# A change to a kernel

A Trainium2 kernel in Tile. Each change is traced through the code before it is run; then its result is given, and at the end why.

## The inputs

From the reference program:

~~~python
D_MODEL = 1024
BATCH = 1
SEQ = 1024
DEPTH = 1
MIX_WIDTH = D_MODEL
CONV_WIDTH = MIX_WIDTH // 2
CONV_GROUPS = 8
CONV_K = 3
RET_WIDTH = MIX_WIDTH - CONV_WIDTH
RET_HEADS = 4
RET_HEAD_DIM = RET_WIDTH // RET_HEADS
RET_CHUNK = 128
ROPE_BASE = 10000.0
D_FF = 4 * D_MODEL
NORM_EPS = 1e-6
IN_COLS = 3 * CONV_WIDTH + 4 * RET_WIDTH
kernel_name = "hymba_conv_retention_hybrid"
_drawn_inputs = setup_inputs
def setup_inputs(seed: int = 0) -> dict:
    key = jax.random.key(seed)
    ks = jax.random.split(key, 11)
    f32 = jnp.float32
    x = jax.random.normal(ks[0], (BATCH, SEQ, D_MODEL), f32)
    norm1_g = 1.0 + 0.05 * jax.random.normal(ks[1], (D_MODEL,), f32)
    w_in = jax.random.normal(ks[2], (D_MODEL, IN_COLS), f32) * D_MODEL ** -0.5
    conv_w = jax.random.normal(ks[3], (CONV_K, CONV_WIDTH), f32) * CONV_K ** -0.5
    conv_norm_g = 1.0 + 0.05 * jax.random.normal(ks[4], (CONV_WIDTH,), f32)
    ret_norm_g = 1.0 + 0.05 * jax.random.normal(ks[5], (RET_WIDTH,), f32)
    w_out = jax.random.normal(ks[6], (MIX_WIDTH, D_MODEL), f32) * MIX_WIDTH ** -0.5
    norm2_g = 1.0 + 0.05 * jax.random.normal(ks[7], (D_MODEL,), f32)
    w_up = jax.random.normal(ks[8], (D_MODEL, D_FF), f32) * D_MODEL ** -0.5
    w_down = jax.random.normal(ks[9], (D_FF, D_MODEL), f32) * D_FF ** -0.5
    final_norm_g = 1.0 + 0.05 * jax.random.normal(ks[10], (D_MODEL,), f32)
    return {"x": x, "norm1_g": norm1_g, "w_in": w_in, "conv_w": conv_w,
            "conv_norm_g": conv_norm_g, "ret_norm_g": ret_norm_g, "w_out": w_out,
            "norm2_g": norm2_g, "w_up": w_up, "w_down": w_down,
            "final_norm_g": final_norm_g}
def setup_inputs(seed=0):
    import zlib
    import numpy as np
    out = dict(_drawn_inputs(seed))
    spreads = {}
    factors = {'ret_norm_g': 3.195, 'conv_norm_g': 2.812}
    for name, (base, spread) in spreads.items():
        noise = np.random.default_rng([zlib.crc32(name.encode()), seed]).standard_normal(out[name].shape)
        drawn = base * np.exp(spread * noise) if base else spread * noise
        out[name] = __import__('jax').numpy.asarray(drawn.astype(out[name].dtype))
    for name, factor in factors.items():
        out[name] = (out[name] * factor).astype(out[name].dtype)
    return out
~~~

## The kernel

This version passes the check below.

~~~python
from contextlib import ExitStack
import numpy as np
import concourse.bass as bass
import concourse.tile as tile
from concourse import mybir
from concourse.masks import make_identity
from concourse._compat import with_exitstack
F32 = mybir.dt.float32
F32R = mybir.dt.float32r
AF = mybir.ActivationFunctionType
ALU = mybir.AluOpType
PSUM = bass.MemoryType.PSUM
P = 128
D = 1024
T = 1024
H = 512
KT = D // P
FF = 4096
NH = 4
NC_ = T // P
NBLK = FF // D
EPS = 1e-6
G1, G2, GF, CW, CG, RG = 0, 8, 16, 24, 36, 40
NSMALL = 44
IN_ORDER = [12, 13, 16, 17, 14, 15, 18, 19] + list(range(12)) + [20, 21, 22, 23]
@with_exitstack
def hybrid_layer(
    ctx: ExitStack,
    tc: tile.TileContext,
    xT: bass.AP,
    w_in: bass.AP,
    w_v: bass.AP,
    w_out: bass.AP,
    w_up: bass.AP,
    w_down: bass.AP,
    small: bass.AP,
    rope: bass.AP,
    decay: bass.AP,
    zeta: bass.AP,
    outT: bass.AP,
):
    nc = tc.nc
    act, dve, pool = nc.scalar, nc.vector, nc.gpsimd
    gammas = [1.0 - 2.0 ** (-5.0 - h) for h in range(NH)]
    cp = ctx.enter_context(tc.tile_pool(name="cp", bufs=1))
    big = ctx.enter_context(tc.tile_pool(name="big", bufs=40))
    wp = ctx.enter_context(tc.tile_pool(name="wp", bufs=2))
    tp = ctx.enter_context(tc.tile_pool(name="tp", bufs=5))
    pm = ctx.enter_context(tc.tile_pool(name="pm", bufs=4, space=PSUM))
    pr = ctx.enter_context(tc.tile_pool(name="pr", bufs=4, space=PSUM))
    mixer = ctx.enter_context(ExitStack())
    xp = mixer.enter_context(tc.tile_pool(name="xp", bufs=1))
    ctx.enter_context(tc.manual_schedule())
    n_ = [0]
    def nm(s):
        n_[0] += 1
        return f"{s}{n_[0]}"
    def unit(dt=F32, s="u"):
        return big.tile([P, T], dt, tag="u", name=nm(s))
    def tmp():
        return tp.tile([P, H], F32, tag="t", name=nm("t"))
    def whole(tag):
        return cp.tile([P, T], F32, tag=tag, name=nm(tag))
    def bank(pool_=None):
        return (pool_ or pm).tile([P, H], F32, tag="b", name=nm("b"))
    def f32(ap):
        return ap.bitcast(F32)
    hs = [slice(0, H), slice(H, T)]
    sm = cp.tile([P, NSMALL], F32, name="sm")
    nc.sync.dma_start(sm, small)
    xt = [unit(s="xt") for _ in range(KT)]
    wv = [unit(s="wv") for _ in range(KT // 2)]
    for k in range(KT):
        nc.sync.dma_start(xt[k][:, hs[0]], xT[k * P : (k + 1) * P, hs[0]])
        nc.sync.dma_start(wv[k // 2][:, hs[k % 2]], w_v[k * P : (k + 1) * P, :])
    for k in range(KT):
        nc.sync.dma_start(xt[k][:, hs[1]], xT[k * P : (k + 1) * P, hs[1]])
    stream = [w_in[f] for f in IN_ORDER] + [w_out[i] for i in range(KT)]
    for b in range(NBLK):
        stream += [w_up[b * KT + f] for f in range(KT)]
        stream += [w_down[b, i] for i in range(KT)]
    raws, parts = [], []
    def fetch_w():
        if stream:
            raw = wp.tile([P, KT, P], F32, tag="wr", name=nm("wr"))
            nc.sync.dma_start(raw, stream.pop(0))
            raws.append(raw)
    def split_w(raw, hi, lo):
        for c in (slice(0, 4), slice(4, 8)):
            act.copy(hi[:, c, :], raw[:, c, :])
            dve.tensor_sub(lo[:, c, :], raw[:, c, :], f32(hi[:, c, :]))
    def prepare_w():
        if raws:
            if len(stream) + len(raws) < KT - 1:
                hi = unit(F32R, "wdh").rearrange("p (a b) -> p a b", b=P)
                lo = unit(F32R, "wdl").rearrange("p (a b) -> p a b", b=P)
            else:
                hi = wp.tile([P, KT, P], F32R, tag="wh", name=nm("wh"))
                lo = wp.tile([P, KT, P], F32R, tag="wl", name=nm("wl"))
            split_w(raws.pop(0), hi, lo)
            parts.append((hi, lo))
            fetch_w()
    fetch_w()
    fetch_w()
    ones = cp.tile([P, P], F32, name="ones")
    dve.memset(ones, 1.0)
    onesr = cp.tile([P, P], F32R, name="onesr")
    dve.tensor_copy(onesr, ones)
    eps = cp.tile([P, 1], F32, name="eps")
    dve.memset(eps, EPS)
    blk = xp.tile([P, P], F32, name="blk")
    dve.memset(blk, 0.0)
    dve.memset(blk[0:64, 0:64], 1.0)
    dve.memset(blk[64:128, 64:128], 1.0)
    blkr = xp.tile([P, P], F32R, name="blkr")
    dve.tensor_copy(blkr, blk)
    ident = xp.tile([P, P], F32, name="ident")
    make_identity(nc, ident)
    def split_scaled(src, g, sl, hi, lo):
        act.activation(hi[:, sl], src[:, sl], AF.Copy, scale=g)
        dve.scalar_tensor_tensor(
            lo[:, sl], src[:, sl], g, f32(hi[:, sl]), ALU.mult, ALU.subtract
        )
    def add_square(ssq, src, sl, first):
        if first:
            act.square(ssq[:, sl], src[:, sl])
        else:
            t = tmp()
            n = sl.stop - sl.start
            act.square(t[:, :n], src[:, sl])
            pool.tensor_add(ssq[:, sl], ssq[:, sl], t[:, :n])
    uh = [unit(F32R, "uh") for _ in range(KT)]
    ul = [unit(F32R, "ul") for _ in range(KT)]
    vh = [unit(F32R, "vh") for _ in range(KT // 2)]
    vl = [unit(F32R, "vl") for _ in range(KT // 2)]
    ssq = whole("ssq")
    R = whole("R")
    for half, sl in enumerate(hs):
        for k in range(KT):
            split_scaled(xt[k], sm[:, G1 + k : G1 + k + 1], sl, uh[k], ul[k])
            if half == 0:
                vs = hs[k % 2]
                act.copy(vh[k // 2][:, vs], wv[k // 2][:, vs])
                dve.tensor_sub(vl[k // 2][:, vs], wv[k // 2][:, vs], f32(vh[k // 2][:, vs]))
            add_square(ssq, xt[k], sl, k == 0)
    prepare_w()
    dec = xp.tile([P, NH, P], F32, name="dec")
    nc.sync.dma_start(dec, decay)
    zxt = xp.tile([P, NH], F32, name="zxt")
    nc.sync.dma_start(zxt, zeta)
    ropes = [unit(s="rope") for _ in range(6)]
    for i, t in enumerate(ropes):
        nc.sync.dma_start(t, rope[i])
    def rnorm_tokens(ssq_, sl, R, pool_=pr):
        n = sl.stop - sl.start
        b = bank(pool_)
        nc.tensor.matmul(b[:, :n], ones, ssq_[:, sl], start=True, stop=True)
        t = tmp()
        act.activation(t[:, :n], b[:, :n], AF.Sqrt, bias=eps, scale=1.0 / D)
        dve.reciprocal(R[:, sl], t[:, :n])
    v = [unit(s="v") for _ in range(NC_ // 2)]
    rtok = cp.tile([P, NC_], F32, name="rtok")
    zr = xp.tile([P, NH, NC_], F32, name="zr")
    for half in range(2):
        vb = [bank(pr if half else pm) for _ in range(4)]
        for k in range(KT):
            vs = hs[k % 2]
            for a, b in ((uh, vh), (uh, vl), (ul, vh)):
                for i in range(4):
                    tsl = slice((half * 4 + i) * P, (half * 4 + i + 1) * P)
                    nc.tensor.matmul(
                        vb[i],
                        a[k][:, tsl],
                        b[k // 2][:, vs],
                        start=(k == 0 and a is uh and b is vh),
                        stop=(k == KT - 1 and a is ul),
                    )
            if half == 1 and k == 3:
                for sl in hs:
                    rnorm_tokens(ssq, sl, R, pm)
                for i in (0, 1, 4, 5, 2, 3):
                    pool.tensor_mul(ropes[i], ropes[i], R)
                for c, sl in ((0, hs[0]), (4, hs[1])):
                    t = tmp().rearrange("p (a b) -> p a b", b=P)
                    dve.tensor_mul(
                        t,
                        R[:, sl].rearrange("p (a b) -> p a b", b=P),
                        ident[:, None, :].to_broadcast([P, 4, P]),
                    )
                    dve.reduce_sum(rtok[:, c : c + 4], t, axis=mybir.AxisListType.X)
                for h in range(NH):
                    dve.tensor_scalar_mul(zr[:, h, :], rtok, zxt[:, h : h + 1])
        for i in range(4):
            c = half * 4 + i
            act.copy(v[c // 2][:, hs[c % 2]], vb[i])
    prepare_w()
    def project(w, rh, rl, segs=hs, korder=range(KT), mid={}):
        hi, lo = w
        out = [bank() for _ in segs]
        ks = list(korder)
        for n, k in enumerate(ks):
            if n in mid:
                mid[n]()
            for j, (a, r) in enumerate(((hi, rh), (hi, rl), (lo, rh))):
                for b, sl in zip(out, segs):
                    nc.tensor.matmul(
                        b[:, : sl.stop - sl.start],
                        a[:, k, :],
                        r[k][:, sl],
                        start=(n == 0 and j == 0),
                        stop=(n == len(ks) - 1 and j == 2),
                    )
        return out
    y_h = [None] * KT
    y_l = [None] * KT
    asked, begun, ending, y_ends = [], [], [], []
    def begin():
        while asked and 2 * len(begun) + len(ending) < 4:
            y, w, inv_n, done = asked.pop(0)
            sq = tmp()
            sh, slo = (xp.tile([P, H], F32R, tag="s", name=nm("s"), bufs=4) for _ in range(2))
            act.square(sq, y)
            act.copy(sh, sq)
            dve.tensor_sub(slo, sq, f32(sh))
            begun.append((w, sh, slo, inv_n, done))
    def sums():
        for w, sh, slo, inv_n, done in begun:
            b = bank(pr)
            nc.tensor.matmul(b, w, sh, start=True, stop=False)
            nc.tensor.matmul(b, w, slo, start=False, stop=True)
            rt = xp.tile([P, H], F32, tag="s", name=nm("r"), bufs=4)
            act.activation(rt, b, AF.Sqrt, bias=eps, scale=inv_n)
            ending.append((rt, done))
        begun.clear()
    def end():
        for rt, done in ending:
            dve.reciprocal(rt, rt)
        for rt, done in ending:
            done(rt)
        end_y()
        ending.clear()
    def put_y(idx, sl, yn):
        act.copy(y_h[idx][:, sl], yn)
        y_ends.append((y_l[idx][:, sl], yn, y_h[idx][:, sl]))
    def end_y():
        for lo, yn, hi in y_ends:
            dve.tensor_sub(lo, yn, f32(hi))
        y_ends.clear()
    def new_y(idx):
        if y_h[idx] is None:
            y_h[idx], y_l[idx] = unit(F32R, "yh"), unit(F32R, "yl")
    steps = []
    def step():
        while steps:
            try:
                next(steps[0])
                break
            except StopIteration:
                steps.pop(0)
    def tile_in(evac, more=False):
        z = project(parts.pop(0), uh, ul, mid={4: step, 7: sums} if more else {7: sums})
        prepare_w()
        evac(z)
        step()
        begin()
        end()
    def rot_tiles(ct, st):
        ac, as_ = unit(s="ac"), unit(s="as")
        def evac_a(A):
            for half, sl in enumerate(hs):
                dve.tensor_mul(ac[:, sl], A[half], ct[:, sl])
                dve.tensor_mul(as_[:, sl], A[half], st[:, sl])
        tile_in(evac_a, True)
        q = [unit(s="q") for _ in range(2)]
        def evac(B):
            for half, sl in enumerate(hs):
                t2, t3 = tmp(), tmp()
                dve.tensor_mul(t2, B[half], st[:, sl])
                dve.tensor_mul(t3, B[half], ct[:, sl])
                lo_, up_ = slice(0, 64), slice(64, 128)
                pool.tensor_sub(q[0][lo_, sl], ac[lo_, sl], t2[lo_])
                dve.tensor_sub(q[1][lo_, sl], ac[up_, sl], t2[up_])
                dve.tensor_add(q[0][up_, sl], t3[lo_], as_[lo_, sl])
                pool.tensor_add(q[1][up_, sl], t3[up_], as_[up_, sl])
        tile_in(evac, True)
        return q
    o_n = {}
    def gate_tile(h):
        g = unit(s="g")
        def evac(z):
            new_y(4 + h)
            t = [tmp(), tmp()]
            for half, sl in enumerate(hs):
                dve.tensor_mul(t[half], z[half], R[:, sl])
                act.activation(g[:, sl], t[half], AF.Silu)
            for half, sl in enumerate(hs):
                dve.scalar_tensor_tensor(
                    t[half], g[:, sl], sm[:, RG + h : RG + h + 1], o_n[h][:, sl],
                    ALU.mult, ALU.mult,
                )
                put_y(4 + h, sl, t[half])
            end_y()
        tile_in(evac)
    def retention(p, q, k):
        h0 = 2 * p
        S = None
        pend = None
        o = [unit(s="o") for _ in range(2)]
        for c in range(NC_ + 1):
            new = None
            if c < NC_:
                sl = slice(c * P, (c + 1) * P)
                bs = bank(pr)
                for j in range(2):
                    nc.tensor.matmul(
                        bs[:, j * P : (j + 1) * P], k[j][:, sl], q[j][:, sl], start=True, stop=True
                    )
                kz = None
                if c < NC_ - 1:
                    bt = bank(pr)
                    for j in range(2):
                        nc.tensor.transpose(bt[:, j * P : (j + 1) * P], k[j][:, sl], ident)
                sc = xp.tile([P, 2 * P], F32, tag="h", name=nm("h"), bufs=4)
                dve.scalar_tensor_tensor(
                    sc, bs[:, : 2 * P], rtok[:, c : c + 1],
                    dec[:, h0 : h0 + 2, :].rearrange("p a b -> p (a b)"), ALU.mult, ALU.mult,
                )
                if c < NC_ - 1:
                    kz = xp.tile([P, 2 * P], F32, tag="h", name=nm("h"), bufs=4)
                    for j in range(2):
                        act.activation(
                            kz[:, j * P : (j + 1) * P],
                            bt[:, j * P : (j + 1) * P],
                            AF.Copy,
                            scale=zr[:, h0 + j, c : c + 1],
                        )
                new = (c, sc, kz)
            if pend is not None:
                pc, sc, kz = pend
                psl = slice(pc * P, (pc + 1) * P)
                vt = v[pc // 2]
                v0 = (pc % 2) * H + h0 * P
                bo = bank(pr)
                for j in range(2):
                    js = slice(j * P, (j + 1) * P)
                    vj = vt[:, v0 + j * P : v0 + (j + 1) * P]
                    nc.tensor.matmul(bo[:, js], vj, sc[:, js], start=True, stop=(S is None))
                    if S is not None:
                        nc.tensor.matmul(bo[:, js], S[:, js], q[j][:, psl], start=False, stop=True)
                if kz is not None:
                    bk = bank(pr)
                    for j in range(2):
                        js = slice(j * P, (j + 1) * P)
                        vj = vt[:, v0 + j * P : v0 + (j + 1) * P]
                        nc.tensor.matmul(bk[:, js], kz[:, js], vj, start=True, stop=True)
                for j in range(2):
                    act.copy(o[j][:, psl], bo[:, j * P : (j + 1) * P])
                if kz is not None:
                    Sn = xp.tile([P, 2 * P], F32, tag="S", name=nm("S"), bufs=2)
                    if S is None:
                        dve.tensor_copy(Sn, bk[:, : 2 * P])
                    else:
                        for j in range(2):
                            js = slice(j * P, (j + 1) * P)
                            dve.scalar_tensor_tensor(
                                Sn[:, js], S[:, js], gammas[h0 + j] ** P, bk[:, js], ALU.mult, ALU.add
                            )
                    S = Sn
                if pc % 4 == 3:
                    half = pc // 4
                    for j in range(2):
                        def done(rt, j=j, half=half):
                            pool.tensor_mul(o[j][:, hs[half]], o[j][:, hs[half]], rt)
                            o_n[h0 + j] = o[j]
                        asked.append((o[j][:, hs[half]], onesr, 1.0 / P, done))
            pend = new
            yield
    def conv_tiles(i):
        a, cv = unit(s="a"), unit(s="cv")
        w = [sm[:, CW + 3 * i + j : CW + 3 * i + j + 1] for j in range(3)]
        def evac_c(z):
            for half, sl in enumerate(hs):
                dve.tensor_mul(a[:, sl], z[half], R[:, sl])
        def evac_h(z):
            for half, sl in enumerate(hs):
                t = tmp()
                dve.tensor_mul(t, z[half], R[:, sl])
                pool.tensor_mul(a[:, sl], a[:, sl], t)
            for sl in hs:
                act.activation(cv[:, sl], a[:, sl], AF.Copy, scale=w[2])
                for j in (1, 2):
                    to = slice(max(sl.start, j), sl.stop)
                    dve.scalar_tensor_tensor(
                        cv[:, to], a[:, to.start - j : to.stop - j], w[2 - j], cv[:, to],
                        ALU.mult, ALU.add,
                    )
        def evac_b(z):
            new_y(i)
            for half, sl in enumerate(hs):
                t = tmp()
                dve.tensor_mul(t, z[half], R[:, sl])
                pool.tensor_mul(a[:, sl], t, cv[:, sl])
                def done(rt, sl=sl):
                    yn = tmp()
                    dve.scalar_tensor_tensor(
                        yn, a[:, sl], sm[:, CG + i : CG + i + 1], rt, ALU.mult, ALU.mult
                    )
                    put_y(i, sl, yn)
                asked.append((a[:, sl], blkr, 1.0 / 64, done))
        for evac in (evac_c, evac_h, evac_b):
            tile_in(evac)
    q0 = rot_tiles(ropes[0], ropes[1])
    k0 = rot_tiles(ropes[4], ropes[5])
    steps.append(retention(0, q0, k0))
    q1 = rot_tiles(ropes[2], ropes[3])
    k1 = rot_tiles(ropes[4], ropes[5])
    steps.append(retention(1, q1, k1))
    for i in range(4):
        conv_tiles(i)
    for h in range(NH):
        gate_tile(h)
    assert not (steps and next(steps[0], 1) is None) and not asked and not begun
    x2 = [unit(s="x2") for _ in range(KT)]
    for i in range(KT):
        nc.sync.dma_start(x2[i], xT[i * P : (i + 1) * P, :])
    u2h = [unit(F32R, "u2h") for _ in range(KT)]
    u2l = [unit(F32R, "u2l") for _ in range(KT)]
    ssq2 = whole("ssq")
    for i in range(KT):
        z = project(parts.pop(0), y_h, y_l)
        for half, sl in enumerate(hs):
            dve.tensor_add(x2[i][:, sl], x2[i][:, sl], z[half])
            split_scaled(x2[i], sm[:, G2 + i : G2 + i + 1], sl, u2h[i], u2l[i])
            add_square(ssq2, x2[i], sl, i == 0)
        prepare_w()
    R2 = whole("R")
    mixer.close()
    def second_norm():
        for sl in hs:
            rnorm_tokens(ssq2, sl, R2)
    for b in range(NBLK):
        hh, hl = [], []
        for f in range(KT):
            z = project(parts.pop(0), u2h, u2l, mid={6: second_norm} if b == 0 and f == 0 else {})
            prepare_w()
            th, tl = unit(F32R, "hh"), unit(F32R, "hl")
            for half, sl in enumerate(hs):
                a = tmp()
                act.activation(a, z[half], AF.Relu)
                pool.tensor_mul(a, a, R2[:, sl])
                s = tmp()
                act.square(s, a)
                dve.tensor_copy(th[:, sl], s)
                dve.tensor_sub(tl[:, sl], s, f32(th[:, sl]))
            hh.append(th)
            hl.append(tl)
        if b < NBLK - 1:
            for i in range(KT):
                z = project(parts.pop(0), hh, hl)
                for half, sl in enumerate(hs):
                    dve.tensor_add(x2[i][:, sl], x2[i][:, sl], z[half])
                prepare_w()
    wd = []
    R3, ssq3 = whole("R"), whole("ssq")
    def finish(sl):
        rnorm_tokens(ssq3, sl, R3)
        for i in range(KT):
            dve.scalar_tensor_tensor(
                x2[i][:, sl], x2[i][:, sl], sm[:, GF + i : GF + i + 1], R3[:, sl],
                ALU.mult, ALU.mult,
            )
            nc.sync.dma_start(outT[i * P : (i + 1) * P, sl], x2[i][:, sl])
    last = None
    for sl in (slice(0, 512), slice(512, 768), slice(768, 1024)):
        n = sl.stop - sl.start
        for i in range(KT):
            if len(wd) == i:
                wd.append(parts.pop(0))
            z = project(wd[i], hh, hl, segs=[sl])[0]
            dve.tensor_add(x2[i][:, sl], x2[i][:, sl], z[:, :n])
            add_square(ssq3, x2[i], sl, i == 0)
            prepare_w()
            if i == 1 and last:
                finish(last)
        last = sl
    finish(last)
def _constants():
    half = P // 2
    inv = np.float32(1) / (10000.0 ** (np.arange(half) / half)).astype(np.float32)
    ang = (np.arange(T, dtype=np.float32)[None, :] * inv[:, None]).astype(np.float64)
    cos, sin = (np.tile(f(ang), (2, 1)) for f in (np.cos, np.sin))
    lg = np.log(1.0 - 2.0 ** (-5.0 - np.arange(NH)))
    i = np.arange(P)
    xi = np.exp(lg[:, None] * (np.arange(T) % P + 1.0)[None])
    xi = [np.repeat(xi[2 * p : 2 * p + 2], half, axis=0) for p in range(2)]
    rope = np.stack([cos * xi[0], sin * xi[0], cos * xi[1], sin * xi[1], cos, sin])
    scale = P**-0.5
    decay = np.where(
        (i[None, :] >= i[:, None])[:, None, :],
        np.exp(lg[None, :] * (-1.0 - i)[:, None])[:, :, None] * scale,
        0.0,
    )
    zeta = np.exp(lg[None, :] * (P - 1.0 - i)[:, None]) * scale
    return [np.ascontiguousarray(a, np.float32) for a in (rope, decay, zeta)]
def kernel(x, norm1_g, w_in, conv_w, conv_norm_g, ret_norm_g, w_out, norm2_g, w_up, w_down,
           final_norm_g):
    import concourse.bacc as bacc
    from concourse.bass_utils import run_bass_kernel_spmd
    def arr(a):
        return np.asarray(a)
    def cols(a, n):
        return arr(a).reshape(n, P).T
    def tiles(w, order):
        w = arr(w)
        return np.stack([w[:, o].reshape(-1, P, P).transpose(1, 0, 2) for o in order])
    wi = arr(w_in)
    r = np.arange(P)
    order = []
    for i in range(4):
        order += [H + i * P + r, 2 * H + i * P + r, i * P + r]
    half = np.arange(64)
    for base in (3 * H, 4 * H):
        for p in range(2):
            for part in range(2):
                order.append(
                    np.concatenate([base + (2 * p + j) * P + part * 64 + half for j in range(2)])
                )
    for i in range(4):
        order.append(6 * H + i * P + r)
    full = [i * P + r for i in range(KT)]
    wd = arr(w_down)
    small = np.concatenate(
        [
            cols(norm1_g, 8),
            cols(norm2_g, 8),
            cols(final_norm_g, 8),
            arr(conv_w).reshape(3, 4, P).transpose(2, 1, 0).reshape(P, 12),
            cols(conv_norm_g, 4),
            cols(ret_norm_g, 4),
        ],
        axis=1,
    )
    rope, decay, zeta = _constants()
    arrays = {
        "xT": arr(x)[0].T,
        "w_in_t": tiles(wi, order),
        "w_v": wi[:, 5 * H : 6 * H],
        "w_out_t": tiles(w_out, full),
        "w_up_t": tiles(w_up, [i * P + r for i in range(FF // P)]),
        "w_down_t": np.stack([tiles(wd[b * D : (b + 1) * D], full) for b in range(FF // D)]),
        "small": small,
        "rope": rope,
        "decay": decay,
        "zeta": zeta,
    }
    arrays = {k: np.ascontiguousarray(a) for k, a in arrays.items()}
    nc = bacc.Bacc(
        "TRN2", target_bir_lowering=False, num_devices=1, dynamic_dma_scratch_size=1024
    )
    args = [
        nc.dram_tensor(k, a.shape, mybir.dt.from_np(a.dtype), kind="ExternalInput").ap()
        for k, a in arrays.items()
    ]
    args.append(nc.dram_tensor("outT", (D, T), F32, kind="ExternalOutput").ap())
    with tile.TileContext(nc) as tc:
        hybrid_layer(tc, *args)
    res = run_bass_kernel_spmd(nc, [arrays], core_ids=[0])
    return np.ascontiguousarray(res.results[0]["outT"].T)[None]
~~~

## The check

Each version is built for the chip and then run in the instruction-level simulator with its race detector on. The run must end, and the outputs must be finite and agree with the reference within bounds. A version can fail by a data race, a semaphore race, a deadlock, NaN or inf, wrong values, a read of memory that it has not written, or a refusal by the build. The simulator fills memory that was never written with NaN and refuses most reads of bytes that still belong to an earlier tile. Tile gives a tile its slot at its first write; tiles of one tag take their slots in the order in which the code first writes them, while other ready work may be reordered; a deadlock over slots is found when the kernel is built. The race detector takes semaphore waits and drains, with what follows from them, as order. Queue order serves between TensorE's matmuls and transposes, except in the row-tile case below; on another engine it does not order a compute instruction's write after an earlier compute instruction's read, whatever the distance. It also counts as data races, when nothing orders them, two engines on one PSUM bank and 32-partition quadrant, reads included; two matmuls from different row tiles of one tiling mode into one bank and quadrant; and two Pool instructions in which different Q7 cores both read or both write the same 16 partitions, the cores being counted from each operand's start partition. A wait on an engine's compute instruction covers its earlier compute instructions. Most reads of SBUF or PSUM bytes last written under another tensor's name are refused, padding included.

## Change 1, to the kernel above

~~~diff
--- before.py
+++ after.py
@@ -18,8 +18,11 @@
 FF = 4096
 NH = 4
 NC_ = T // P
-NBLK = FF // D
+HB = 512
+NBLK = FF // HB
+NP_ = FF // (2 * P)
 EPS = 1e-6
+BLOCKS = ("11", "12", "21", "22")
 G1, G2, GF, CW, CG, RG = 0, 8, 16, 24, 36, 40
 NSMALL = 44
 IN_ORDER = [12, 13, 16, 17, 14, 15, 18, 19] + list(range(12)) + [20, 21, 22, 23]
@@ -44,7 +47,8 @@
     gammas = [1.0 - 2.0 ** (-5.0 - h) for h in range(NH)]
     cp = ctx.enter_context(tc.tile_pool(name="cp", bufs=1))
     big = ctx.enter_context(tc.tile_pool(name="big", bufs=40))
-    wp = ctx.enter_context(tc.tile_pool(name="wp", bufs=2))
+    rw = ctx.enter_context(tc.tile_pool(name="rw", bufs=4))
+    wp = ctx.enter_context(tc.tile_pool(name="wp", bufs=4))
     tp = ctx.enter_context(tc.tile_pool(name="tp", bufs=5))
     pm = ctx.enter_context(tc.tile_pool(name="pm", bufs=4, space=PSUM))
     pr = ctx.enter_context(tc.tile_pool(name="pr", bufs=4, space=PSUM))
@@ -59,8 +63,6 @@
         return big.tile([P, T], dt, tag="u", name=nm(s))
     def tmp():
         return tp.tile([P, H], F32, tag="t", name=nm("t"))
-    def whole(tag):
-        return cp.tile([P, T], F32, tag=tag, name=nm(tag))
     def bank(pool_=None):
         return (pool_ or pm).tile([P, H], F32, tag="b", name=nm("b"))
     def f32(ap):
@@ -75,36 +77,52 @@
         nc.sync.dma_start(wv[k // 2][:, hs[k % 2]], w_v[k * P : (k + 1) * P, :])
     for k in range(KT):
         nc.sync.dma_start(xt[k][:, hs[1]], xT[k * P : (k + 1) * P, hs[1]])
-    stream = [w_in[f] for f in IN_ORDER] + [w_out[i] for i in range(KT)]
-    for b in range(NBLK):
-        stream += [w_up[b * KT + f] for f in range(KT)]
-        stream += [w_down[b, i] for i in range(KT)]
-    raws, parts = [], []
-    def fetch_w():
-        if stream:
-            raw = wp.tile([P, KT, P], F32, tag="wr", name=nm("wr"))
-            nc.sync.dma_start(raw, stream.pop(0))
+    feed = []
+    for f in IN_ORDER:
+        feed += [(w_in[f, c], rw) for c in range(2)]
+    for half in range(2):
+        for i in range(KT):
+            feed += [(w_out[i, c], rw) for c in range(2)]
+    raws, plan, parts = [], [], []
+    def fetch():
+        if feed:
+            src, pool_ = feed.pop(0)
+            raw = pool_.tile([P, 4, P], F32, tag="r", name=nm("r"))
+            nc.sync.dma_start(raw, src)
             raws.append(raw)
-    def split_w(raw, hi, lo):
-        for c in (slice(0, 4), slice(4, 8)):
-            act.copy(hi[:, c, :], raw[:, c, :])
-            dve.tensor_sub(lo[:, c, :], raw[:, c, :], f32(hi[:, c, :]))
-    def prepare_w():
-        if raws:
-            if len(stream) + len(raws) < KT - 1:
-                hi = unit(F32R, "wdh").rearrange("p (a b) -> p a b", b=P)
-                lo = unit(F32R, "wdl").rearrange("p (a b) -> p a b", b=P)
-            else:
-                hi = wp.tile([P, KT, P], F32R, tag="wh", name=nm("wh"))
-                lo = wp.tile([P, KT, P], F32R, tag="wl", name=nm("wl"))
-            split_w(raws.pop(0), hi, lo)
-            parts.append((hi, lo))
-            fetch_w()
-    fetch_w()
-    fetch_w()
+    def take():
+        raw = raws.pop(0)
+        fetch()
+        return raw
+    def split_piece(raw):
+        hi = wp.tile([P, 4, P], F32R, tag="wh", name=nm("wh"))
+        lo = wp.tile([P, 4, P], F32R, tag="wl", name=nm("wl"))
+        act.copy(hi, raw)
+        dve.tensor_sub(lo, raw, f32(hi))
+        return hi, lo
+    staged = []
+    def stage(n=1):
+        for _ in range(n):
+            if plan:
+                src, split = plan.pop(0)
+                staged.append((src(), split))
+    def prepare(n=1):
+        for _ in range(n):
+            if not staged:
+                stage()
+            if staged:
+                src, split = staged.pop(0)
+                parts.append(split(src))
+                if deep:
+                    stage()
+    plain = (take, split_piece)
+    deep = []
+    plan += [plain] * len(feed)
+    for _ in range(3):
+        fetch()
     ones = cp.tile([P, P], F32, name="ones")
     dve.memset(ones, 1.0)
-    onesr = cp.tile([P, P], F32R, name="onesr")
+    onesr = xp.tile([P, P], F32R, name="onesr")
     dve.tensor_copy(onesr, ones)
     eps = cp.tile([P, 1], F32, name="eps")
     dve.memset(eps, EPS)
@@ -133,8 +151,8 @@
     ul = [unit(F32R, "ul") for _ in range(KT)]
     vh = [unit(F32R, "vh") for _ in range(KT // 2)]
     vl = [unit(F32R, "vl") for _ in range(KT // 2)]
-    ssq = whole("ssq")
-    R = whole("R")
+    ssq = xp.tile([P, T], F32, name="ssq")
+    R = xp.tile([P, T], F32, name="R")
     for half, sl in enumerate(hs):
         for k in range(KT):
             split_scaled(xt[k], sm[:, G1 + k : G1 + k + 1], sl, uh[k], ul[k])
@@ -143,7 +161,7 @@
                 act.copy(vh[k // 2][:, vs], wv[k // 2][:, vs])
                 dve.tensor_sub(vl[k // 2][:, vs], wv[k // 2][:, vs], f32(vh[k // 2][:, vs]))
             add_square(ssq, xt[k], sl, k == 0)
-    prepare_w()
+    prepare(2)
     dec = xp.tile([P, NH, P], F32, name="dec")
     nc.sync.dma_start(dec, decay)
     zxt = xp.tile([P, NH], F32, name="zxt")
@@ -193,23 +211,29 @@
         for i in range(4):
             c = half * 4 + i
             act.copy(v[c // 2][:, hs[c % 2]], vb[i])
-    prepare_w()
-    def project(w, rh, rl, segs=hs, korder=range(KT), mid={}):
-        hi, lo = w
-        out = [bank() for _ in segs]
-        ks = list(korder)
-        for n, k in enumerate(ks):
-            if n in mid:
-                mid[n]()
-            for j, (a, r) in enumerate(((hi, rh), (hi, rl), (lo, rh))):
-                for b, sl in zip(out, segs):
-                    nc.tensor.matmul(
-                        b[:, : sl.stop - sl.start],
-                        a[:, k, :],
-                        r[k][:, sl],
-                        start=(n == 0 and j == 0),
-                        stop=(n == len(ks) - 1 and j == 2),
-                    )
+    prepare(2)
+    def mm(piece, banks, rhs, start, stop, ks=range(4)):
+        hi, lo = piece
+        ops = [(a, r, k) for k in ks for a, r in ((hi, 0), (hi, 1), (lo, 0))]
+        for i, (a, r, k) in enumerate(ops):
+            for n, b in enumerate(banks):
+                nc.tensor.matmul(
+                    b, a[:, k, :], rhs(n, k)[r],
+                    start=(start and i == 0), stop=(stop and i == len(ops) - 1),
+                )
+    def project(rh, rl, half=(), mid=()):
+        out = [bank() for _ in hs]
+        for c in range(2):
+            mm(
+                parts.pop(0), out,
+                lambda n, k: (rh[4 * c + k][:, hs[n]], rl[4 * c + k][:, hs[n]]),
+                c == 0, c == 1,
+            )
+            if c == 0:
+                for f in half:
+                    f()
+        for f in mid:
+            f()
         return out
     y_h = [None] * KT
     y_l = [None] * KT
@@ -258,8 +282,8 @@
             except StopIteration:
                 steps.pop(0)
     def tile_in(evac, more=False):
-        z = project(parts.pop(0), uh, ul, mid={4: step, 7: sums} if more else {7: sums})
-        prepare_w()
+        z = project(uh, ul, [step] if more else [], [sums])
+        prepare(2)
         evac(z)
         step()
         begin()
@@ -423,67 +447,341 @@
     x2 = [unit(s="x2") for _ in range(KT)]
     for i in range(KT):
         nc.sync.dma_start(x2[i], xT[i * P : (i + 1) * P, :])
-    u2h = [unit(F32R, "u2h") for _ in range(KT)]
-    u2l = [unit(F32R, "u2l") for _ in range(KT)]
-    ssq2 = whole("ssq")
-    for i in range(KT):
-        z = project(parts.pop(0), y_h, y_l)
-        for half, sl in enumerate(hs):
-            dve.tensor_add(x2[i][:, sl], x2[i][:, sl], z[half])
-            split_scaled(x2[i], sm[:, G2 + i : G2 + i + 1], sl, u2h[i], u2l[i])
-            add_square(ssq2, x2[i], sl, i == 0)
-        prepare_w()
-    R2 = whole("R")
+    un = [None] * KT
     mixer.close()
-    def second_norm():
-        for sl in hs:
-            rnorm_tokens(ssq2, sl, R2)
+    hp = ctx.enter_context(tc.tile_pool(name="hp", bufs=4))
+    rv = ctx.enter_context(tc.tile_pool(name="rv", bufs=3))
+    st = ctx.enter_context(tc.tile_pool(name="st", bufs=2))
+    def square_into(ssq, src, first):
+        n = src.shape[-1]
+        if first:
+            act.square(ssq[:, :n], src)
+        else:
+            t = tmp()
+            act.square(t[:, :n], src)
+            pool.tensor_add(ssq[:, :n], ssq[:, :n], t[:, :n])
+    def rnorm(sums_, r):
+        n = r.shape[-1]
+        b = bank(pr)
+        for i, q in enumerate(sums_):
+            nc.tensor.matmul(b[:, :n], ones, q, start=(i == 0), stop=(i == len(sums_) - 1))
+        t = tmp()
+        act.activation(t[:, :n], b[:, :n], AF.Sqrt, bias=eps, scale=1.0 / D)
+        dve.reciprocal(r, t[:, :n])
+    U = {}
+    def put_hi(name, j, src):
+        u = unit(F32R, "U")
+        act.copy(u[:, :H], src)
+        U.setdefault(name, [None] * 4)[j] = (u[:, :H], u[:, H:])
+    def put_lo(name, j, src, eng=dve):
+        hi, lo = U[name][j]
+        eng.tensor_sub(lo, src, f32(hi))
+    def put_block(name, j, src):
+        put_hi(name, j, src)
+        put_lo(name, j, src)
+    r_half = [None, None]
+    def norm_half(half, ssq):
+        r_half[half] = ssq[:, :H]
+        rnorm([ssq[:, :H], ssq[:, H:]], r_half[half])
+    def normed(k, half, eng):
+        eng.tensor_mul(un[k][:, hs[half]], un[k][:, hs[half]], r_half[half])
+    def out_tile(i, half, ssq):
+        sl = hs[half]
+        b = bank()
+        for c in range(2):
+            mm(
+                parts.pop(0), [b],
+                lambda n, k: (y_h[4 * c + k][:, sl], y_l[4 * c + k][:, sl]),
+                c == 0, c == 1,
+            )
+        prepare(2)
+        dve.tensor_add(x2[i][:, sl], x2[i][:, sl], b)
+        if i < KT - 1:
+            square_into(ssq[:, :H], x2[i][:, sl], i == 0)
+        else:
+            act.square(ssq[:, H:], x2[i][:, sl])
+        if un[i] is None:
+            un[i] = unit(s="un")
+        act.activation(un[i][:, sl], x2[i][:, sl], AF.Copy, scale=sm[:, G2 + i : G2 + i + 1])
+    EARLY = 2
+    order0, order1 = (5, 6, 7, 4, 3), (1, 2, 5, 6, 7, 4, 3)
+    def pair_plan(p, order):
+        s_ = {}
+        def get(name):
+            if name not in s_:
+                s_[name] = take()
+            return s_[name]
+        def s1():
+            if "s1" not in s_:
+                a21, a22 = get("21"), get("22")
+                s_["s1"] = st.tile([P, 4, P], F32, tag="s", name=nm("s"))
+                pool.tensor_add(s_["s1"], a21, a22)
+            return s_["s1"]
+        def s2():
+            if "s2" not in s_:
+                s_["s2"] = s1()
+                pool.tensor_sub(s_["s2"], s_["s2"], get("11"))
+            return s_["s2"]
+        def s3():
+            pool.tensor_sub(get("21"), get("11"), get("21"))
+            return get("21")
+        def s4():
+            pool.tensor_sub(get("12"), get("12"), s2())
+            return get("12")
+        src = {
+            1: lambda: get("11"), 2: lambda: get("12"), 3: s4, 4: lambda: get("22"),
+            5: s1, 6: s2, 7: s3,
+        }
+        return [(src[n], split_piece) for n in order]
+    def feed_pair(p, names):
+        for n in names:
+            feed.append((w_up[p, BLOCKS.index(n)], rv if n in ("11", "12") else rw))
+    for p in range(EARLY):
+        feed_pair(p, ("11", "12"))
+        plan += [plain, plain]
+    for names in (("21", "22"), ("11",), ("12",)):
+        for p in range(EARLY):
+            feed_pair(p, names)
+    plan += [x for xs in zip(*(pair_plan(p, order0) for p in range(EARLY))) for x in xs]
     for b in range(NBLK):
-        hh, hl = [], []
-        for f in range(KT):
-            z = project(parts.pop(0), u2h, u2l, mid={6: second_norm} if b == 0 and f == 0 else {})
-            prepare_w()
-            th, tl = unit(F32R, "hh"), unit(F32R, "hl")
+        for p in (2 * b, 2 * b + 1):
+            if p >= EARLY:
+                feed_pair(p, ("11", "12", "21", "22"))
+                plan += pair_plan(p, order1)
+        if b < NBLK - 1:
+            feed += [(w_down[b, i], rw) for i in range(KT)]
+            plan += [plain] * KT
+    def last_piece(raw):
+        u = unit(F32R, "wd").rearrange("p (c a b) -> p c a b", a=4, b=P)
+        act.copy(u[:, 0], raw)
+        dve.tensor_sub(u[:, 1], raw, f32(u[:, 0]))
+        return u[:, 0], u[:, 1]
+    feed += [(w_down[NBLK - 1, i], rw) for i in range(KT)]
+    plan += [(take, last_piece)] * KT
+    for half in range(2):
+        ssq2 = hp.tile([P, T], F32, tag="u", name=nm("ssq"))
+        for i in range(KT):
+            if half == 1:
+                if i == 1:
+                    norm_half(0, ssq_first)
+                for j in ((), (0,), (1,), (2,), (3,), (4,), (5, 6), (7,))[i]:
+                    normed(j, 0, dve)
+                    put_block("11" if j < 4 else "21", j % 4, un[j][:, hs[0]])
+            out_tile(i, half, ssq2)
+        ssq_first = ssq2
+    deep.append(1)
+    stage(2)
+    hid = {}
+    def new_hid(p):
+        for m in (2 * p, 2 * p + 1):
+            hid[m] = (hp.tile([P, T], F32R, tag="u", name=nm("hh")), unit(F32R, "hl"))
+    def put_hid(m, half, c, soon=False):
+        hh, hl = hid[m]
+        sl = hs[half]
+        if soon:
+            dve.scalar_tensor_tensor(c, c, 0.0, c, ALU.max, ALU.mult)
+        else:
+            act.activation(c, c, AF.Relu)
+            act.square(c, c)
+        act.copy(hh[:, sl], c)
+        owed.append(lambda: dve.tensor_sub(hl[:, sl], c, f32(hh[:, sl])))
+    owed = []
+    def pay():
+        while owed:
+            owed.pop(0)()
+    def product(n):
+        name = {1: "11", 2: "21", 3: "22", 4: "t4", 5: "t1", 6: "t2", 7: "t3"}[n]
+        b = bank((pm, pr)[n % 2])
+        mm(parts.pop(0), [b], lambda _, k: U[name][k], True, True)
+        pay()
+        return b
+    def add(a, b):
+        t = tmp()
+        dve.tensor_add(t, a, b)
+        return t
+    def first_products(p):
+        b = product(1)
+        p1 = tmp()
+        act.copy(p1, b)
+        prepare()
+        b = product(2)
+        new_hid(p)
+        c = add(p1, b)
+        prepare()
+        put_hid(2 * p, 0, c)
+        return p1
+    class Pair:
+        def __init__(self, p, p1):
+            self.p, self.acc = p, p1
+        def go(self, n):
+            self.take(n, product(n))
+        def take(self, n, b):
+            p, acc = self.p, self.acc
+            ready = None
+            if n == 5:
+                self.b5 = b
+            if n in (6, 7, 4):
+                dve.tensor_add(acc, acc, b)
+            if n == 6:
+                self.u4 = add(acc, self.b5)
+            if n == 7:
+                ready = (2 * p + 1, 1, add(acc, self.b5))
+            if n == 3:
+                dve.tensor_add(self.u4, self.u4, b)
+                ready = (2 * p, 1, self.u4)
+            if n == 4:
+                ready = (2 * p + 1, 0, acc)
+            soon = p % 2 and n in (4, 3)
+            if not soon:
+                prepare()
+            if ready:
+                put_hid(*ready, soon)
+            if soon:
+                prepare()
+    early, sums2 = [], []
+    for p in range(EARLY):
+        b = product(1)
+        p1 = tmp()
+        act.copy(p1, b)
+        early.append(Pair(p, p1))
+        if p == 0:
+            norm_half(1, ssq2)
+            prepare()
+        b = product(2)
+        if p == 0:
+            prepare()
+        sums2.append((p, p1, b))
+    lo_, hi_ = hs
+    def first_sums():
+        for p, p1, b in sums2:
+            new_hid(p)
+            put_hid(2 * p, 0, add(p1, b))
+    def t1():
+        for j in range(4):
+            normed(j, 1, dve)
+            pool.tensor_sub(un[j][:, lo_], un[j][:, hi_], un[j][:, lo_])
+            put_hi("t1", j, un[j][:, lo_])
+        for j in range(4):
+            normed(4 + j, 1, dve)
+            put_lo("t1", j, un[j][:, lo_])
+    def t2():
+        for j in range(4):
+            dve.tensor_sub(un[j][:, lo_], un[4 + j][:, hi_], un[j][:, lo_])
+            put_hi("t2", j, un[j][:, lo_])
+            if j:
+                put_lo("t2", j - 1, un[j - 1][:, lo_])
+        put_lo("t2", 3, un[3][:, lo_])
+    def t3():
+        for j in range(4):
+            pool.tensor_sub(un[j][:, hi_], un[4 + j][:, hi_], un[j][:, hi_])
+            put_block("t3", j, un[j][:, hi_])
+    def t4():
+        for j in range(4):
+            pool.tensor_sub(un[4 + j][:, lo_], un[4 + j][:, lo_], un[j][:, lo_])
+            put_block("t4", j, un[4 + j][:, lo_])
+    def t22():
+        for j in range(4):
+            put_hi("22", j, un[4 + j][:, hi_])
+            put_lo("22", j, un[4 + j][:, hi_], pool)
+    t1()
+    prepare(2)
+    for n, then in ((5, t2), (6, t3), (7, t4), (4, t22), (3, None)):
+        bs = [product(n) for _ in early]
+        if then:
+            then()
+        if n == 6:
+            first_sums()
+        for pair, b in zip(early, bs):
+            pair.take(n, b)
+    for b in range(NBLK):
+        for p in (2 * b, 2 * b + 1):
+            if p >= EARLY:
+                pair = Pair(p, first_products(p))
+                for n in order1[2:]:
+                    pair.go(n)
+        if b == NBLK - 1:
+            break
+        hk = [hid[4 * b + k] for k in range(4)]
+        def rhs(n, k):
+            return hk[k][0][:, hs[n]], hk[k][1][:, hs[n]]
+        for i in range(KT):
+            if i < 2:
+                if i == 0:
+                    ws = [parts.pop(0), parts.pop(0)]
+                    zs = [[bank(q) for _ in hs] for q in (pr, pm)]
+                    for w, z in zip(ws, zs):
+                        mm(w, z, rhs, True, False, (0, 1, 3))
+                    pay()
+                mm(ws[i], zs[i], rhs, False, True, (2,))
+                z = zs[i]
+            else:
+                z = [bank() for _ in hs]
+                mm(parts.pop(0), z, rhs, True, True)
+            prepare()
             for half, sl in enumerate(hs):
-                a = tmp()
-                act.activation(a, z[half], AF.Relu)
-                pool.tensor_mul(a, a, R2[:, sl])
-                s = tmp()
-                act.square(s, a)
-                dve.tensor_copy(th[:, sl], s)
-                dve.tensor_sub(tl[:, sl], s, f32(th[:, sl]))
-            hh.append(th)
-            hl.append(tl)
-        if b < NBLK - 1:
-            for i in range(KT):
-                z = project(parts.pop(0), hh, hl)
-                for half, sl in enumerate(hs):
-                    dve.tensor_add(x2[i][:, sl], x2[i][:, sl], z[half])
-                prepare_w()
+                dve.tensor_add(x2[i][:, sl], x2[i][:, sl], z[half])
+    hk = [hid[4 * b + k] for k in range(4)]
+    pay()
     wd = []
-    R3, ssq3 = whole("R"), whole("ssq")
-    def finish(sl):
-        rnorm_tokens(ssq3, sl, R3)
-        for i in range(KT):
-            dve.scalar_tensor_tensor(
-                x2[i][:, sl], x2[i][:, sl], sm[:, GF + i : GF + i + 1], R3[:, sl],
-                ALU.mult, ALU.mult,
-            )
-            nc.sync.dma_start(outT[i * P : (i + 1) * P, sl], x2[i][:, sl])
+    ssq3, R3 = unit(s="ssq"), unit(s="R3")
+    finishing = []
+    def finish(sl, sums_, out):
+        n = sl.stop - sl.start
+        G = T // n
+        rnorm(sums_, R3[:, sl])
+        r = R3[:, sl][:, None, :]
+        def scale(g, eng):
+            o3 = out[g].rearrange("p (a b) -> p a b", b=n)
+            eng.tensor_mul(o3, o3, r.to_broadcast([P, G, n]))
+            dst = outT[g * G * P : (g + 1) * G * P, sl].rearrange("(a p) b -> p a b", p=P)
+            nc.sync.dma_start(dst, o3)
+        finishing.extend(
+            lambda g=g: scale(g, pool if g == 1 else dve) for g in range(len(out))
+        )
     last = None
     for sl in (slice(0, 512), slice(512, 768), slice(768, 1024)):
         n = sl.stop - sl.start
+        G = T // n
+        out = []
         for i in range(KT):
             if len(wd) == i:
                 wd.append(parts.pop(0))
-            z = project(wd[i], hh, hl, segs=[sl])[0]
-            dve.tensor_add(x2[i][:, sl], x2[i][:, sl], z[:, :n])
-            add_square(ssq3, x2[i], sl, i == 0)
-            prepare_w()
-            if i == 1 and last:
-                finish(last)
-        last = sl
-    finish(last)
+            z = bank((pm, pr)[i % 2])[:, :n]
+            def rhs(_, k):
+                return hk[k][0][:, sl], hk[k][1][:, sl]
+            if n == H and i == 0:
+                mm(wd[0], [z], rhs, True, False, (0, 1))
+                wd.append(parts.pop(0))
+                z1 = bank(pr)
+                mm(wd[1], [z1], rhs, True, False, (0, 1))
+                mm(wd[0], [z], rhs, False, True, (3, 2))
+            elif n == H and i == 1:
+                z = z1
+                mm(wd[1], [z], rhs, False, True, (3, 2))
+            else:
+                mm(wd[i], [z], rhs, True, True)
+            prepare()
+            x = x2[i][:, sl]
+            dve.tensor_add(x, x, z)
+            if i < KT - 1:
+                square_into(ssq3[:, sl], x, i == 0)
+            else:
+                sq = tmp()[:, :n]
+                act.square(sq, x)
+            if i % G == 0:
+                out.append(unit(s="out"))
+            act.activation(
+                out[-1][:, (i % G) * n : (i % G + 1) * n], x, AF.Copy,
+                scale=sm[:, GF + i : GF + i + 1],
+            )
+            if i == 3 and last:
+                finish(*last)
+            elif finishing:
+                finishing.pop(0)()
+        last = (sl, [ssq3[:, sl], sq], out)
+    finish(*last)
+    while finishing:
+        finishing.pop(0)()
 def _constants():
     half = P // 2
     inv = np.float32(1) / (10000.0 ** (np.arange(half) / half)).astype(np.float32)
@@ -510,9 +808,9 @@
         return np.asarray(a)
     def cols(a, n):
         return arr(a).reshape(n, P).T
-    def tiles(w, order):
+    def pieces(w, order):
         w = arr(w)
-        return np.stack([w[:, o].reshape(-1, P, P).transpose(1, 0, 2) for o in order])
+        return np.stack([w[:, o].reshape(-1, 4, P, P).transpose(0, 2, 1, 3) for o in order])
     wi = arr(w_in)
     r = np.arange(P)
     order = []
@@ -543,11 +841,13 @@
     rope, decay, zeta = _constants()
     arrays = {
         "xT": arr(x)[0].T,
-        "w_in_t": tiles(wi, order),
+        "w_in_t": pieces(wi, order),
         "w_v": wi[:, 5 * H : 6 * H],
-        "w_out_t": tiles(w_out, full),
-        "w_up_t": tiles(w_up, [i * P + r for i in range(FF // P)]),
-        "w_down_t": np.stack([tiles(wd[b * D : (b + 1) * D], full) for b in range(FF // D)]),
+        "w_out_t": pieces(w_out, full),
+        "w_up_t": pieces(w_up, [i * P + r for i in range(FF // P)]).reshape(NP_, 4, P, 4, P),
+        "w_down_t": np.stack(
+            [pieces(wd[b * HB : (b + 1) * HB], full)[:, 0] for b in range(NBLK)]
+        ),
         "small": small,
         "rope": rope,
         "decay": decay,
~~~

### Trace

**Step 1. Hunks in order.**
- Constants: `HB = 512`, `NBLK = FF // HB` = 8, `NP_` = 16.
- Pools: `wp` goes to four half-size slots per tag, `rw` is new (4). `big` (40) and `tp` (5) stand in context, unaltered. `whole` goes.
- Weight feed: `feed`/`plan`/`staged`/`parts` with `take`, `split_piece`, `stage`, `prepare`.
- `onesr`, `ssq`, `R` move to `xp`.
- `project` now uses two pieces through `mm`.
- After `mixer.close()`: pools `hp` (4), `rv` (3), `st` (2). The up-projection becomes seven products per pair, with operand blocks `U` held in tag "u", and hidden tiles `hh` in `hp`, `hl` in "u".
- Down-projection and tail: blocks of four k tiles, `finishing` closures.
- Host: `pieces` and new weight layouts.

**Step 2. Space, in bytes per partition.** `big` is 40*4096 = 163840, `tp` 10240, `rw` 8192, `wp` 2*4*2048 = 16384. The late pools are `hp` 16384, `rv` 6144, `st` 4096. `cp` holds `sm` 176, `ones` 512, `eps` 4, `rtok` 32, about 768 with padding. The sum is 226048. Partitions have 224 KiB = 229376, and the build asks for 1024 of scratch, leaving about 228,200. In the mixer phase, `xp` holds R and ssq 8192, four 512-byte squares (`onesr`, `blk`, `blkr`, `ident`) 2048, `dec` 2048, the "s" tag 8192, "h" 4096, "S" 2048 and small ones, about 26.8 KB, near the late 26.6 KB. Both fit.

**Step 3. Is the algebra right?** `pieces(w_up)` reshaped to `(NP_, 4, P, 4, P)` gives index 2*(f%2)+c, so "11","12" are the first feature tile's two k halves and "21","22" the second's. `s1` = A21+A22, `s2` = s1-A11, `s3` = A11-A21, `s4` = A12-s2. `t1` = B12-B11, `t2` = B22-t1, `t3` = B22-B12, `t4` = B21-t2. With the sign of `t4` flipped, `if n in (6, 7, 4)` adding every term gives C21 = P1+P6+P7+P4. C22 is `add(acc, self.b5)` at n=7, C12 is `u4` plus P3, and C11 is P1+P2. All four blocks agree with the product; values are not the fault.

**Step 4. PSUM banks in the early pairs.** `bank((pm, pr)[n % 2])`: `pr` receives P1(0), the `rnorm` bank, P1(1), P5(0), then P5(1), P7(0), P7(1) and P3(0) over freed ones; the last read of P5(0) is at n=7. `pm` holds P2(0), P2(1), P6(0), P6(1), and P4 follows `first_sums`. Four suffice in each pool.

**Step 5. Slots of tag "t" (5) in the early pairs.** `act.copy(p1, b)` makes two accumulators, live until n=4. At n=6 `first_sums()` runs `put_hid(2 * p, 0, add(p1, b))` for p=0 and p=1: two more tiles, c0 and c1. Each is still to be read by `owed.append(lambda: dve.tensor_sub(hl[:, sl], c, ...))`, issued only when `pay()` is next called, in the first `product(7)`. Between them come `pair.take(6, b)` twice, each with `self.u4 = add(acc, self.b5)`. The live set is acc0, acc1, c0, c1, u4(0), then u4(1): six tiles for five slots. The sixth is a DVE add that must wait for c0's reader, which is a DVE subtract written later. With `tc.manual_schedule()` keeping code order, this is a cycle. The builder's code for it is not printed; were it free to move the subtract ahead, the wait could be met. So a count that does not lean on that is wanted.

The same shape recurs at n=7: acc0, acc1, u4(0), u4(1), C22(0), C22(1), again six, with C22(0)'s subtract owed until `product(4)`.

**Step 6. Slots of tag "u" (40), where first writes keep code order.** During `out_tile` half 1: `x2` 8, `un` 8, `y_h`/`y_l` 16, and the blocks "11" and "21" 8 by i=7. That is exactly 40, which closes. After the last `out_tile` the 16 y tiles are free: 24 live.
- `t1()` adds 4: 28. `t2()` adds 4: 32. `t3()` adds 4: 36.
- First `product(7)`: `pay()` first-writes `hl` of hid[0] and hid[2]: 38.
- `t4()`: for each j, `pool.tensor_sub(un[4 + j][:, lo_], un[4 + j][:, lo_], un[j][:, lo_])` is the last read of `un[j]`, then `put_block` takes one slot. It gains 4 and frees 4: 38, namely `x2` 8, `un[4..7]` 4, U 24, `hl` 2.
- The takes at n=7 put hid[1] and hid[3]; the first `product(4)` calls `pay()`, and their `hl` get first writes: 40.
- `t22()` is then called before the n=4 takes. `put_hi("22", 0, un[4][:, hi_])` makes `u = unit(F32R, "U")` and runs `act.copy(u[:, :H], src)`: tile number 41.

Can any of the 40 be free? `x2` is used by the down-projection. The U blocks "11", "21" and t1 to t4 serve pairs 2 to 15 in the later `pair.go(n)`. The four `hl` are read by the first down-projection. `un[4]` is read by this very copy and by the `put_lo` after it, so it frees only once the new tile has been written. The same holds for `un[5..7]`. No slot can come free, and no reordering helps, because the `hl` tiles precede in first-write order.

**Step 7. Remaining places.** The steady state, U 28 + `x2` 8 + `hl` 4 = 40, fits, since a block's `hl` are freed by its down-projection before the next block's. `hp` holds two `ssq` tiles, then four `hh`, the `ssq` tiles released after `normed`; that closes. New GpSimd operands such as `un` and the raw weight tiles lie in SBUF, so the engine's lack of PSUM access, which the Trainium skill's PSUM page states, is not violated.

**Step 8. Weighing.** The algebra, banks and space close. Two slot waits do not: the tag "t" cycle at n=6, certain in code order, and the tag "u" wait in `t22()`, certain in any order that keeps first writes as coded. Both are the same class, found while the kernel is built. The forecast is a deadlock over tile slots in the early pairs.

Verdict before the run: it deadlocks (chance of passing: 6 in 100).

### Result

The version deadlocked.

~~~text
DeadlockException: Deadlock detected!
Tile t772_3851 (needed by I-3852, InstTensorTensor from kernel.py::600) is waiting for a slot of tag 't' of pool 'tp' (bufs=5); all of that tag's slots are held by t721_3633, t732_3681, t762_3826, t767_3835, t768_3841.
Tile r785_3911 (needed by I-3912, InstDMACopy from kernel.py::91) is waiting for a slot of tag 'r' of pool 'rw' (bufs=4); all of that tag's slots are held by r714_3608, r730_3665, r771_3847, r775_3857.
If the tiles on a line above must be live at the same time, raise bufs= for their tag or give some of them another tag.
  line 865, in kernel: with tile.TileContext(nc) as tc:
~~~

## Trying a fix

Step 5's cycle: t772 is `u4(1)`; t721, t732, t762, t767, t768 are acc0, acc1, c0, c1, `u4(0)`. r785 waits for r714, the raw "22" of pair 1, split behind t772. The early loop must pay after each take; step 6's `t22` must precede the second `hl` pair.

~~~diff
--- before.py
+++ after.py
@@ -686,12 +686,13 @@
     t1()
     prepare(2)
-    for n, then in ((5, t2), (6, t3), (7, t4), (4, t22), (3, None)):
+    for n, then in ((5, (t2,)), (6, (t3,)), (7, (t4, t22)), (4, ()), (3, ())):
         bs = [product(n) for _ in early]
-        if then:
-            then()
+        for f in then:
+            f()
         if n == 6:
             first_sums()
         for pair, b in zip(early, bs):
             pair.take(n, b)
+            pay()
     for b in range(NBLK):
         for p in (2 * b, 2 * b + 1):
~~~

Tag "t" peaks at five, with a release already written before each sixth tile. Tag "u" holds 38 before and after `t4` and `t22`, at most 40 between, then 40 with the last two `hl`. The added `pay()` also writes the second half of `hid[0]`'s `hl` before the first down-projection reads k=0, a read that the deadlock hid. No space is added. The risk is a further fault in the long, unreached tail. Chance of passing: 85 in 100.

The patched version gave wrong values.

~~~text
output 0 (1, 1024, 1024): relative error 3.415e-01 (under 2e-2 is asked for); farthest at (0, 586, 784): -0.009230435825884342 for -2.4516842365264893
~~~

### A second try, on top of the first

The first deadlock is gone; the wrong values were hidden behind it. `stage(2)` leaves two sources staged, and each `prepare` with `deep` set keeps that depth. In `order1`, popping product 2's source leaves product 5's staged and then runs product 6's. `s2()` subtracts "11" in place from the tile that `s1()` returned for product 5, before `split_piece` reads it. From pair 2 on, P5 is therefore s2*t1, not s1*t1. It enters only C12 and C22, tokens 512 and up, where 586 lies. `order0` alternates pairs, so pairs 0 and 1 escape. The split of 5 must precede the source of 6: a depth of one gives that. A second tile per pair would need a third `st` slot and space.

~~~diff
--- before.py
+++ after.py
@@ -571,5 +571,5 @@
         ssq_first = ssq2
     deep.append(1)
-    stage(2)
+    stage(1)
     hid = {}
     def new_hid(p):
~~~

With one source staged, `prepare` splits s1 before it runs `s2()`; "21" and "12" are likewise rewritten only after their needed reads. Takes keep the feed's order, and three raws stay outstanding. The second early "12" still waits in `rv` for `s3()` of pair 0, written before its own use, so no slot cycle appears. Space and parts ahead are unchanged. The printed point fits this fault; a second value fault elsewhere is the remaining risk. Chance of passing: 90 in 100.

The patched version passed the check.

The run confirms that the staging depth was the remaining value fault; the patched version was not run on a chip. Neither the move of `t22` nor any `pay()` was tested alone. The patch cures both faults and gives up one staged source and some deferral in the early pairs. In the first try, "must pay after each take" is false: by count of live tiles a sixth "t" slot also serves, with 228096 bytes in the late phase; the mixer phase would come to 228256, just over the about 228,200 there are, so something there would have to shrink, and one payment before the first down-projection reads k=0 is still needed.

## Why change 1 failed

Two rules decide the case. A tile's slot comes back only after its last reader. Under `tc.manual_schedule()` that reader was not moved ahead of the tile that needed the slot, and the message gives the tag `bufs=5`. Before the change each hidden tile's subtract stood in the same loop pass as the tile it read, so no debt crossed to another pair.

The second rule is that a source staged ahead must keep its bytes until its split. Tile orders conflicting accesses as the code writes them. An in-place write placed before the read is therefore kept there, and the read gets the new value without an error. Before the change `prepare_w` split each fetched raw directly, and no weight tile was rewritten. Two interleaved pairs hide the slip; a single pair, whose products 5 and 6 are neighbours, shows it.

On a chip. The build stops while the instructions are being ordered, so no program exists and nothing reaches a chip.

The trace in hindsight. Step 5 decided the first stop and named its tiles. It left open whether the builder might move the subtract ahead; the message settles that it did not. Step 6's shortage in `t22()` recounts, but no run shows it alone, since the earlier stop hid it. Step 6 misplaces a reader: the blocks "11" and "21" serve the later pairs in `first_products`, not in `pair.go(n)`, and stay live all the same.

Step 3's formulas are right, but "values are not the fault" went too far. It checked the algebra and not the order in which `stage` and `split_piece` touch the tile shared by `s1()` and `s2()`. Nor did the trace follow the debts past n=3. There the second half of the `hl` of `hid[0]` was still owed when the first down-projection read it, and the `pay()` in the early loop settles that too.

Step 2's 226048 stands.

To carry over. When a change defers a tile's last reader into a queue such as `owed` or `staged`, count the live tiles of that tag at each allocation against `bufs`, check that the reader that frees a slot is written before the tile that needs it, or else neither waits for that tile nor stands behind its write on an engine, and check that no in-place write to the tile comes before the deferred read.
